# A change to a kernel

A Trainium2 kernel in raw Bass. Each change is traced through the code before it is run; then its result is given, and at the end why.

## The inputs

From the reference program:

~~~python
D_MODEL = 1024
BATCH = 1
SEQ = 256
DEPTH = 1
PLE_DIM = 256
EPS = 1e-6
SSD_HEADS = 16
SSD_HEAD_DIM = 64
SSD_INNER = SSD_HEADS * SSD_HEAD_DIM
SSD_GROUPS = 2
SSD_STATE = 64
SSD_CONV = 4
SSD_CHUNK = 128
SSD_CONV_CH = SSD_INNER + 2 * SSD_GROUPS * SSD_STATE
ATT_HEADS = 16
ATT_HEAD_DIM = 64
ATT_INNER = ATT_HEADS * ATT_HEAD_DIM
MOBA_BLOCK = 256
MOBA_TOPK = 3
MOBA_QCHUNK = 16
ROPE_THETA = 10000.0
IN_SPLITS = (SSD_INNER, SSD_CONV_CH, SSD_HEADS, ATT_INNER, ATT_INNER, ATT_INNER, D_MODEL, D_MODEL)
IN_WIDTH = 7440
N_GROUPS = 4
EXPERTS_PER_GROUP = 8
TOPK_IN_GROUP = 2
D_EXPERT = 256
HY_WIDTH = 512
HY_ORDER = 2
SHORT_CONV = 3
FILTER_EMB = 33
FILTER_HIDDEN = 64
DECAY_TARGET = 1e-2
FAST_DECAY = 0.3
SLOW_DECAY = 1.5
MIN_DECAY = math.log(DECAY_TARGET) / SLOW_DECAY
MAX_DECAY = math.log(DECAY_TARGET) / FAST_DECAY
MLA_HEADS = 8
QK_NOPE = 64
QK_ROPE = 32
QK_DIM = QK_NOPE + QK_ROPE
V_DIM = 64
Q_LORA = 384
KV_LORA = 256
ATTN_WIDTH = MLA_HEADS * V_DIM
def setup_inputs(seed=0):
    out = dict(first_inputs(seed))
    for name, value in second_inputs(seed + 1).items():
        if name != "x":
            out[name + "_2"] = value
    return out
def setup_inputs(seed=0):
    import zlib
    import numpy as np
    out = dict(_drawn_inputs(seed))
    spreads = {}
    factors = {'b_router_group': 8.0,
     'b_router_expert': 3.567,
     'ple_norm_w': 6.897,
     'g_norm_2': 8.0,
     'b_gate_2': 8.0,
     'b_short_2': 8.0,
     'b_f1_2': 8.0,
     'freq_1_2': 8.0,
     'b_f2_2': 8.0,
     'freq_2_2': 8.0,
     'hy_bias_2': 3.079,
     'g_cq_2': 64.0,
     'g_ckv_2': 64.0,
     'g_qn_2': 64.0,
     'g_kn_2': 64.0}
    for name, (base, spread) in spreads.items():
        noise = np.random.default_rng([zlib.crc32(name.encode()), seed]).standard_normal(out[name].shape)
        drawn = base * np.exp(spread * noise) if base else spread * noise
        out[name] = __import__('jax').numpy.asarray(drawn.astype(out[name].dtype))
    for name, factor in factors.items():
        out[name] = (out[name] * factor).astype(out[name].dtype)
    return out
~~~

## The kernel

This version passes the check below. Parts that the changes do not touch are left out, as marked.

~~~python
import math
from contextlib import ExitStack
import numpy as np
import concourse.bass as bass
from concourse import mybir
F32 = mybir.dt.float32
F32R = mybir.dt.float32r
I32 = mybir.dt.int32
U32 = mybir.dt.uint32
ALU = mybir.AluOpType
ACT = mybir.ActivationFunctionType
AX = mybir.AxisListType
# ... lines 13 to 28 left out
CONSTS2 = [("fc", 256), ("fs", 256), ("ic", 256), ("is_", 256), ("cos2", 32), ("sin2", 32), ("fc1", 256), ("fs1", 256),
           ("decay", 1024), ("zT", 256)]
def constants():
# ... lines 32 to 49 left out
    te, th = t[turned], th[:128]
    two["fc"] = tile(np.cos(te[:, None] * th[None, :]))
    two["fs"] = tile(-np.sin(te[:, None] * th[None, :]))
    two["fc1"] = tile(np.cos((te[:, None] + 1) * th[None, :]))
    two["fs1"] = tile(np.sin((te[:, None] + 1) * th[None, :]))
    two["ic"] = np.cos(th[:, None] * te[None, :]) / 256.0
    two["is_"] = -np.sin(th[:, None] * te[None, :]) / 256.0
    tt = np.linspace(0.0, 1.0, L)[:, None]
# ... lines 58 to 71 left out
    cat = lambda spec, d: np.concatenate([d[n] for n, _ in spec], axis=1).astype(np.float32)
    return cat(CONSTS, one), cat(CONSTS1, one), cat(CONSTS2, two), three.astype(np.float32)
class Each(list):
    pass
# ... lines 76 to 79 left out
class Queue:
    def __init__(self, sem):
        self.sem, self.n, self.ops, self.seen = sem, 0, [], {}
    def do(self, fn, *after, inc=1):
# ... lines 84 to 97 left out
        return (self.sem, self.n)
# ... lines 99 to 104 left out
        self.do(fn, after, inc=0)
    def emit(self, eng):
        for waits, fn, inc in self.ops:
# ... lines 108 to 112 left out
            if inc:
                ins.then_inc(self.sem, 1)
def program(nc, A, out):
    ctx = ExitStack()
    with ctx:
        sem = lambda name: ctx.enter_context(nc.semaphore(name))
        sb = lambda name, shape, dt=F32: ctx.enter_context(nc.sbuf_tensor(name, shape, dt))
        PE, AC, DV, PO = (Queue(sem(n)) for n in ("s_pe", "s_act", "s_dve", "s_pool"))
        sp_ops = []
        shared = (("WH", [128, NSPLIT, SLOT], F32R), ("WL", [128, NSPLIT, SLOT], F32R), ("HDh", [128, 1280], F32R),
                  ("HDl", [128, 1280], F32R), ("arena", [128, 18944], F32), ("cv_", [128, 1024], F32),
                  ("sg_", [128, 1024], F32), ("XN", [128, 2, D], F32))
        with ExitStack() as other:
            WHf, WLf, HDhf, HDlf, arena_r, cv_r, sg_r, XN_r = (
                other.enter_context(nc.sbuf_tensor(n + "o", shape, F32 if dt is F32R else F32R))
                for n, shape, dt in shared)
        WH, WL, HDh, HDl, arena, cv_, sg_, XN = (sb(n, shape, dt) for n, shape, dt in shared)
# ... lines 130 to 135 left out
        c1 = sb("c1", [128, sum(n for _, n in CONSTS + CONSTS1)])
        C = {}
        o = 0
        for n, w in CONSTS + CONSTS1:
            C[n] = c1[:, o:o + w]
# ... lines 141 to 143 left out
        def sm(*shape, dt=F32, parts=128):
# ... lines 145 to 147 left out
            assert spos[0] <= 1472
# ... lines 149 to 154 left out
        bfree = [[] for _ in range(8)]
# ... lines 156 to 161 left out
        def bank():
            i = bset[0][bpos[0] % len(bset[0])]
            bpos[0] += 1
            return take(i)
        def dma(q, dst, src, s, *after):
            fn = lambda e: e.dma_start(dst, src)
            if q is None:
                sp_ops.append((list(after), fn, s))
            else:
                q.do(lambda e: e.dma_start(dst, src).then_inc(s, 16), *after, inc=0)
        groups = {}
        def load(group, dst, src, *after, q=None):
            if group not in groups:
                groups[group] = [sem("d_" + group), 0]
            g = groups[group]
            dma(q, dst, src, g[0], *after)
# ... lines 178 to 181 left out
        d_raw = [sem(f"d_w{i}") for i in range(len(raws))]
# ... lines 183 to 211 left out
        def planned_expert(e_):
            vs = [w[e_].rearrange("(p c) n -> p c n", c=8) for w in (wg, wu)]
            for a in (0, 4):
                entry((wg, e_, a), [(v[:, a:a + 4, :], 256 * j) for j, v in enumerate(vs)], 4, 512, nsplit=NSPLIT - 1)
# ... lines 216 to 230 left out
        def ahead():
            while len(split) < len(order):
# ... lines 233 to 242 left out
                th = AC.do(lambda e, hi=hi, rv=rv: e.activation(hi, rv, ACT.Copy), d["arrived"], room)
                tl = DV.do(lambda e, hi=hi, lo=lo, rv=rv: e.tensor_tensor(lo, rv, hi.bitcast(F32), ALU.subtract), th,
# ... lines 245 to 249 left out
        def wslot(w, c0, a):
            ahead()
            key = plan[order[taken[0]]]["key"]
            assert key[0] is w and key[1:] == (c0, a), (key[1:], c0, a)
# ... lines 254 to 267 left out
        for t_ in range(2):
            load("x", X[:, t_, :], xr[:, t_, :])
        load("c0", c1[:, 0:128], cst0, q=AC)
        anw, mnw, pnw, gnw, snw = (sm(8) for _ in range(5))
# ... lines 272 to 277 left out
        gqn, gkn = sm(96), sm(96)
# ... lines 279 to 282 left out
        load("c1", c1[:, 128:], cst1, q=AC)
        load("anw", anw, pc(A["attn_norm_w"], 8), q=AC)
        ident = C["ident"]
        flip = [0]
        def mm(out_, lhsT, rhs, start, stop, *after, inc=0):
            return PE.do(lambda e: e.matmul(out_, lhsT, rhs, start=start, stop=stop, skip_group_check=True),
                         *after, inc=inc)
        def tp(out_, in_, *after, inc=0):
            k = in_.shape[0]
            return PE.do(lambda e: e.transpose(out_, in_, ident[0:k, 0:k]), *after, loaded("c0"), inc=inc)
        def act(out_, in_, f, *after, **kw):
            return AC.do(lambda e: e.activation(out_, in_, f, **kw), *after)
# ... lines 295 to 298 left out
        def tt(out_, a, b, op, *after):
            return DV.do(lambda e: e.tensor_tensor(out_, a, b, op), *after)
# ... lines 301 to 309 left out
        def mm3(out_, l, r, start, stop, *after, inc=0):
            mm(out_, l[0], r[0], start, False, *after)
            mm(out_, l[1], r[0], False, False)
            return mm(out_, l[0], r[1], False, stop, inc=inc)
        def gemm(lhs, tiles, n, after, n0=0):
            kc = len(tiles)
            bk = [bank() for _ in range(2)]
            for c, (w, wt, last) in enumerate(tiles):
# ... lines 318 to 325 left out
        def products(lhs, weight, n, after, then, turned=False):
# ... lines 327 to 329 left out
            for c in range(kc):
# ... lines 331 to 343 left out
                yield
                if c % per == min(1, per - 1) or c == kc - 1:
                    ahead()
        def step(n):
            while n and fills:
                if next(fills[0], 0) == 0:
                    fills.pop(0)
                else:
                    n -= 1
        def fill_project(w, c0, dst, col, f, toks, lhs, kc, after, *more, n=512, turned=False):
            def then(bk, tok):
                for t_ in range(2):
                    k = act(dst[:, t_, col:col + n], bk[t_][1][:, 0:n], f, tok, *more)
                    free(bk[t_], k)
                    toks.append(k)
            fills.append(products(lhs, (w, kc, c0, c0 + n), n, after, then, turned))
        def channels(w, c0, width, after):
            per = SLOT // width
            bk = [bank() for _ in range(0, width, 128)]
            toks = [None] * len(bk)
            for c in range(8):
# ... lines 365 to 367 left out
                for j in range(0, width, 128):
# ... lines 369 to 374 left out
                    toks[i] = tok
# ... lines 376 to 379 left out
            return list(zip(bk, toks))
        def free(b, *toks):
            bfree[b[0]] = list(toks)
        st = [sm(8) for _ in range(2)]
        stn = [0]
        def rms_scale(parts, width, *after, junk, prev=None):
            stn[0] ^= 1
            ss = st[stn[0]][:, 0:len(parts)]
            toks = []
            for i, a in enumerate(parts):
                if i % 2 == 0:
                    toks.append(act(junk[i], a, ACT.Square, *after, prev, accum_out=ss[:, i:i + 1]))
                else:
                    j, s_, a_ = junk[i], ss[:, i:i + 1], a
                    toks.append(DV.do(lambda e, j=j, s_=s_, a_=a_: e.tensor_tensor_reduce(
                        j, a_, a_, 1.0, 0.0, ALU.mult, ALU.add, s_), *after, prev))
            t = ts(ss, ss, 1.0 / width, EPS, ALU.mult, ALU.add, toks)
            n = len(parts)
            mh = C["mhalf"][:, 0:n]
            t = PO.do(lambda e: e.tensor_tensor(ss, ss, mh, ALU.pow), t, loaded("c1"))
            return ss, t
        def transposed(dst, src, kc, w, *after, dfree=None, turned=False):
            toks = Each()
            for c0 in range(0, kc, 2):
                b = bank()
                m = min(2, kc - c0)
                for c in range(c0, c0 + m):
                    for t in range(2):
                        o_ = (c - c0) * 256
                        cut = slice(o_ + t, o_ + t + 255, 2) if turned else slice(o_ + t * 128, o_ + t * 128 + 128)
                        tok = tp(b[1][:, cut], src(t)[:, c:c + (127 * kc) + 1:kc], *after, b[2],
# ... lines 411 to 414 left out
                if w is None:
                    k = act(hi, ps, ACT.Copy, tok, dfree)
                    ev += [tt(lo, ps, hi.bitcast(F32), ALU.subtract, k)] * m
                else:
                    for j in range(m):
                        k = act(hi[:, j, :], ps[:, j, :], ACT.Copy, tok, dfree, scale=w[:, c0 + j:c0 + j + 1])
                    for j in range(m):
                        ev.append(stt(lo[:, j, :], ps[:, j, :], w[:, c0 + j:c0 + j + 1], hi[:, j, :].bitcast(F32),
                                      ALU.mult, ALU.subtract, k))
                free(b, *ev)
                toks += ev
            return toks
        def rms_rows(src, *after, nfree=None):
            sc, t = rms_scale([src[:, 0, :], src[:, 1, :]], D, *after, nfree, junk=[XN[:, 0, :], XN[:, 1, :]])
            return [act(XN[:, 0, :], src[:, 0, :], ACT.Copy, t, scale=sc[:, 0:1]),
                    ts(XN[:, 1, :], src[:, 1, :], sc[:, 1:2], None, ALU.mult, None, t)]
        def rows_T(w, *after, hfree=None):
            return transposed(HT, lambda t_: XN[:, t_, :], 8, w, *after, dfree=hfree)
        def sin_of(dst, ang, n, r, quarter, *after):
            t = ts(n, ang, 1.0 / TWO_PI, 0.25 if quarter else 0.0, ALU.mult, ALU.add, *after)
            t = ts(n, n, MAGIC, None, ALU.add, None, t)
            t = ts(n, n, MAGIC, None, ALU.subtract, None, t)
# ... lines 437 to 480 left out
        for t_ in range(2):
# ... lines 482 to 499 left out
        load("late", gqn, bc(A["g_qn_2"]))
        load("late", gkn, bc(A["g_kn_2"]))
        for i, n in enumerate(("b_f1_2", "freq_1_2", "b_f2_2", "freq_2_2")):
# ... lines 503 to 506 left out
        b = bank()
# ... lines 508 to 518 left out
        ta = [ts(ang[:, i, :], C["invf"], posf[:, i:i + 1], None, ALU.mult, None, t, loaded("c1")) for i in range(2)]
# ... lines 520 to 535 left out
        XD = XN
# ... lines 537 to 543 left out
        for q0, q1 in ((1024, 1536), (1536, 2048), (2048, 2320)):
            got = channels(w_in, q0, q1 - q0, t_h)
            ahead()
            for j, (b, tok) in list(enumerate(got))[::-1 if len(got) == 3 else 1]:
# ... lines 548 to 563 left out
        def project_rope(c0, dst, col, toks, dfree=None):
# ... lines 565 to 567 left out
            for t_ in range(2):
# ... lines 569 to 578 left out
                c_ = tt(rt[2], x2, co, ALU.mult, tok, t_cos, f_)
                d_ = tt(rt[3], x1, si, ALU.mult, tok, t_sin, f_)
                free(bk[t_], d_)
                e_ = tt(ov[:, :, 0:32], rt[0], rt[1], ALU.subtract, a, b_, dfree)
                g_ = tt(ov[:, :, 32:64], rt[2], rt[3], ALU.add, c_, d_, dfree)
                rfree[t_] = g_
                toks += [e_, g_]
        def project(w, c0, dst, col, f, toks, lhs, kc, after, *more, n=512):
# ... lines 587 to 589 left out
            for t_ in range(2):
# ... lines 591 to 595 left out
                toks.append(k)
        project_rope(2320 + 0, Q, 0, t_q)
        project_rope(3344 + 0, K, 0, t_k)
        dt_b = bank()
        for t_ in range(2):
# ... lines 601 to 607 left out
        k2 = stt(e1, m1, -2.0, dt, ALU.mult, ALU.add, k, m)
        k2 = act(e1, e1, ACT.Exp, k2)
        t_ea = act(alog, alog, ACT.Exp, loaded("early"))
        k3 = ts(u1, e1, 1.0, None, ALU.add, None, k2)
        k4 = act(dt, u1, ACT.Ln, k3, m, k2)
        d1, r1 = sm(2, 16), sm(2, 16)
        k5 = ts(d1, u1, 1.0, None, ALU.subtract, None, k3)
        k5 = tt(d1, e1, d1, ALU.subtract, k5)
# ... lines 616 to 623 left out
        for t_ in range(2):
            for j0 in (0, 4):
                b = bank()
# ... lines 627 to 633 left out
        b = bank()
        tok = tp(b[1][:, 0:128], XBC[:, 8, 0:128], t_xbc[8], b[2], inc=1)
# ... lines 636 to 638 left out
        b = bank()
        for t_ in range(2):
            mm(b[1][:, t_ * 16:t_ * 16 + 16], C["tri"], dA[:, t_, :], True, True, t_dA, b[2], loaded("c1"))
        tok = mm(b[1][:, 32:48], C["ones"][:, 0:1].to_broadcast([128, 128]), dA[:, 0, :], True, True, inc=1)
        t_ac = DV.do(lambda e, b=b: e.tensor_copy(Ac, b[1][:, 0:32].rearrange("p (t h) -> p t h", t=2)), tok)
        k = tt(dec, b[1][:, 32:48], Ac[:, 0, :], ALU.subtract, tok, t_ac)
# ... lines 645 to 656 left out
        for g in range(2):
            b = bank()
            for t_ in range(2):
                tok = mm(b[1][:, t_ * 128:t_ * 128 + 128], XBC[g * 64:g * 64 + 64, 8, t_ * 128:t_ * 128 + 128],
# ... lines 661 to 665 left out
        for g in range(2):
            b = bank()
            tok = mm(b[1][:, :], BN, XE[:, g * 512:g * 512 + 512], True, True, t_bn, t_xe, b[2], inc=1)
# ... lines 669 to 672 left out
        def heads_T(dst, src, after, toks):
            for j0 in range(0, 8, 2):
                b = bank()
                for j in (j0, j0 + 1):
                    for t_ in range(2):
                        o_ = (j - j0) * 256 + t_ * 128
                        tok = tp(b[1][:, o_:o_ + 128], src[:, t_, j * 128:j * 128 + 128], after, b[2],
# ... lines 680 to 682 left out
                toks.append(k)
# ... lines 684 to 686 left out
        t_wr = tt(WR[1][:, :, :], wr[:, :, :], WR[0][:, :, :].bitcast(F32), ALU.subtract, k)
# ... lines 688 to 694 left out
        def scores(h):
            j, of, s = h // 2, (h % 2) * 64, h % 4
            b = bank()
            mm(b[1][:, 0:128], QT[of:of + 64, j, 0:128], KT[of:of + 64, j, 0:128], True, True, t_qt, t_kt, b[2])
            tok = mm(b[1][:, 128:384], QT[of:of + 64, j, 128:256], KT[of:of + 64, j, 0:256], True, True, inc=1)
            sv = S_sb[:, s, 0:384]
            k = tt(sv, b[1][:, 0:384], C["matt"], ALU.add, tok, sfree[s])
# ... lines 702 to 710 left out
        def weights_T(h):
            s = h % 4
            b = bank()
# ... lines 714 to 718 left out
        def values(h):
# ... lines 720 to 723 left out
            mm(obk[0][1][:, hc:hc + 64], pv[:, 0:128], V[:, 0, h * 64:h * 64 + 64], True, True, k, t_v, obk[0][2])
            mm(obk[1][1][:, hc:hc + 64], pv[:, 128:256], V[:, 0, h * 64:h * 64 + 64], True, False, obk[1][2])
            tok = mm(obk[1][1][:, hc:hc + 64], pv[:, 256:384], V[:, 1, h * 64:h * 64 + 64], False, True, inc=1)
# ... lines 727 to 738 left out
        for h in range(19):
            if h < 16:
                scores(h)
            step(1)
# ... lines 743 to 746 left out
        step(99)
        t_att = (PE.sem, PE.n)
# ... lines 749 to 754 left out
        for t_ in range(2):
            sub = []
            for h0 in range(0, 16, 4):
                b = bank()
                for h in range(h0, h0 + 4):
                    lh = dA[:, t_, h:h + 1].to_broadcast([128, 128])
                    tok = mm(b[1][:, (h - h0) * 128:(h - h0) * 128 + 128], lh, C["tri"], True, True, t_dA, b[2],
                             inc=(h == h0 + 3))
                ks = [stt(LM[:, h, :], b[1][:, (h - h0) * 128:(h - h0) * 128 + 128], Ac[:, t_, h:h + 1], C["mneg"],
                          ALU.subtract, ALU.add, tok, t_ac, lfree) for h in range(h0, h0 + 4)]
                free(b, ks[-1])
                step(3)
                sub.append(act(LM[:, h0:h0 + 4, :], LM[:, h0:h0 + 4, :], ACT.Exp, ks[-1]))
            for g in range(2):
# ... lines 769 to 771 left out
                b = bank()
                step(2)
                for h in range(8 * g, 8 * g + 8):
                    tok = mm(b[1][:, (h - 8 * g) * 64:(h - 8 * g) * 64 + 64], LM[:, h, :],
# ... lines 776 to 782 left out
                if t_ == 1:
                    b = bank()
                    tok = mm(b[1][:, :], XBC[g * 64:g * 64 + 64, 9, 128:256], PV[g * 64:g * 64 + 64, :], True, True,
# ... lines 786 to 793 left out
        step(99)
# ... lines 795 to 797 left out
        t_oT = transposed(HT, lambda t_: O[:, t_, :], 8, None, t_o, dfree=t_g)
        parts = [Y[:, t_, g * 512:g * 512 + 512] for t_ in range(2) for g in range(2)]
        junk = [XN[:, t_, g * 512:g * 512 + 512] for t_ in range(2) for g in range(2)]
# ... lines 801 to 803 left out
        for i in range(2):
# ... lines 805 to 811 left out
            if i == 0:
                t_yT = transposed(YT, lambda t_: XN[:, t_, :], 8, snw, t_yn, loaded("late"), dfree=[t_y, t_o])
# ... lines 814 to 821 left out
        t_mT = transposed(HT, lambda t_: MG[:, t_, :], 8, None, t_mg, dfree=[(PE.sem, PE.n)])
# ... lines 823 to 834 left out
        t_h = rows_T(mnw, t_n, loaded("late"), hfree=[(PE.sem, PE.n)])
        t_b1 = [t_x, t_mg, t_y, t_qt, t_kt, t_mT]
        iota64, II = arena[:, 18880:18944], HDf[1][:, 1024:1088]
        load("c3", iota64, cst3[:, 0:64], t_b1, q=AC)
        load("c3", II, cst3[:, 64:128], q=AC)
        XNh = arena_r[:, 0:2048].rearrange("p (t d) -> p t d", t=2)
        XNl = XN_r
        t_xh = act(XNh[:, :, :], XN[:, :, :], ACT.Copy, t_n, t_b1)
        t_xl = tt(XNl[:, :, :], XN[:, :, :], XNh[:, :, :].bitcast(F32), ALU.subtract, t_xh, t_h)
        t_zero = DV.do(lambda e: e.memset(rt_[:, 1024:1792], 0.0), t_b1)
        b = bank()
# ... lines 846 to 851 left out
        b = bank()
        for t_ in range(2):
# ... lines 854 to 863 left out
        assert spos[0] <= mark
# ... lines 865 to 867 left out
        def route(t_):
            k = DV.do(lambda e, t_=t_: e.tensor_copy(g8[:, t_, 0:4], lg[:, t_, 0:4]), t_lg, tm)
            yield
            k = DV.do(lambda e, t_=t_: e.max(gm[:, t_, :], g8[:, t_, :]), k)
            yield
            k1 = DV.do(lambda e, t_=t_: e.max_index(gi[:, t_, :], gm[:, t_, :], g8[:, t_, :]), k)
            yield
            k1 = DV.do(lambda e, t_=t_: e.tensor_copy(gf[:, t_, :], gi[:, t_, :]), k1)
            yield
            koh = ts(goh[:, t_, :], C["iota"][:, 0:4], gf[:, t_, 0:1], None, ALU.is_equal, None, k1)
            yield
            k = ts(ge[:, t_, :], lg[:, t_, 0:4], gm[:, t_, 0:1], None, ALU.subtract, None, k)
            yield
            k = act(ge[:, t_, :], ge[:, t_, :], ACT.Exp, k, accum_out=gs_[:, t_:t_ + 1])
            yield
            kg = DV.do(lambda e, t_=t_: e.reciprocal(gs_[:, t_:t_ + 1], gs_[:, t_:t_ + 1]), k)
            yield
# ... lines 885 to 887 left out
            yield
            k = tt(es[:, t_, 0:16], es[:, t_, 0:16], es[:, t_, 16:32], ALU.add, k)
            yield
            k = tt(e8[:, t_, :], es[:, t_, 0:8], es[:, t_, 8:16], ALU.add, k)
            yield
            k = DV.do(lambda e, t_=t_: e.max(em[:, t_, :], e8[:, t_, :]), k)
            yield
            k1 = DV.do(lambda e, t_=t_: e.max_index(ei[:, t_, :], em[:, t_, :], e8[:, t_, :]), k)
            yield
            k1 = DV.do(lambda e, t_=t_: e.tensor_copy(ef[:, t_, :], ei[:, t_, :]), k1)
            yield
            ka = ts(o1[:, t_, :], C["iota"], ef[:, t_, 0:1], None, ALU.is_equal, None, k1)
            yield
            kb = ts(o2[:, t_, :], C["iota"], ef[:, t_, 1:2], None, ALU.is_equal, None, k1)
            yield
            k = ts(w1[:, t_, 1:2], em[:, t_, 1:2], em[:, t_, 0:1], None, ALU.subtract, None, k)
            yield
            k = act(w1[:, t_, 1:2], w1[:, t_, 1:2], ACT.Exp, k)
            yield
            k2 = ts(w1[:, t_, 0:1], w1[:, t_, 1:2], 1.0, None, ALU.add, None, k)
            yield
            k2 = DV.do(lambda e, t_=t_: e.reciprocal(w1[:, t_, 0:1], w1[:, t_, 0:1]), k2)
            yield
            k2 = tt(w1[:, t_, 1:2], w1[:, t_, 1:2], w1[:, t_, 0:1], ALU.mult, k2)
            yield
            k2 = ts(w1[:, t_, :], w1[:, t_, :], gs_[:, t_:t_ + 1], None, ALU.mult, None, k2, kg)
            yield
            k = ts(o1[:, t_, :], o1[:, t_, :], w1[:, t_, 0:1], None, ALU.mult, None, ka, k2)
            yield
            k = stt(o1[:, t_, :], o2[:, t_, :], w1[:, t_, 1:2], o1[:, t_, :], ALU.mult, ALU.add, k, kb)
            yield
# ... lines 919 to 921 left out
            yield
        both = [route(0), route(1)]
        while both:
            both = [g for g in both if next(g, 0) is None]
# ... lines 926 to 936 left out
        b = bank()
        one = C["ones"][:, 0:1].to_broadcast([128, 128])
        mm(b[1][:, 0:32], C["tri"], sel[:, 0, :], True, True, k, b[2])
        mm(b[1][:, 32:64], one, sel[:, 0, :], True, False)
        tok = mm(b[1][:, 32:64], C["tri"], sel[:, 1, :], False, True, inc=1)
        k = tt(sel, b[1][:, 0:64].rearrange("p (t e) -> p t e", t=2), sel, ALU.mult, tok)
        free(b, k)
        t_slot = ts(slot, sel, 1.0, None, ALU.subtract, None, k)
# ... lines 945 to 947 left out
        b = bank()
        tok = mm(b[1][0:1, 0:1], any_, C["ones"][:, 0:1], True, True, k, b[2], inc=1)
# ... lines 950 to 953 left out
        assert sum(w for _, w in CONSTS2) <= 4416
        o = 0
        for n, w in CONSTS2:
            C[n] = c2[:, o:o + w]
            o += w
        C1 = 10752 + sum(w for _, w in CONSTS2[:6])
# ... lines 960 to 962 left out
        KR = arena[:, 4096:6144].rearrange("p (f d) -> p f d", f=2)
        KI = arena[:, 6144:8192].rearrange("p (f d) -> p f d", f=2)
# ... lines 965 to 978 left out
        SG = sg_[:, :].rearrange("p (a l) -> p a l", a=2)
# ... lines 980 to 987 left out
        def gather(q, j):
            b = bank()
            for c in (2 * j, 2 * j + 1):
                for t in range(2):
                    for x in (XNh, XNl):
                        tok = mm(b[1][:, (c % 2) * 256:(c % 2) * 256 + 256], x[:, t, c:c + 1017:8],
# ... lines 994 to 999 left out
            for c in (2 * j, 2 * j + 1):
                ps = b[1][:, (c % 2) * 256:(c % 2) * 256 + 256].rearrange("p (e l) -> p e l", e=4)
                k = stt(XG[q % 2][:, c, :, 64:128], ps, mnw[:, c:c + 1], XG[q % 2][:, c, :, 0:64].bitcast(F32),
                        ALU.mult, ALU.subtract, k, prev)
            free(b, k)
            t_xg[q] = k
        def slots(q):
            b = bank()
# ... lines 1008 to 1016 left out
            b = bank()
            for a in range(2):
                for t in range(2):
                    tok = mm(b[1][:, 2 * a:2 * a + 2], pv[:, t, 2 * a:2 * a + 2, :].rearrange("p e l -> p (e l)"),
                             comb[:, t, 4 * q + 2 * a:4 * q + 2 * a + 2], t == 0, t == 1, t_P[q], t_comb, b[2],
                             inc=(a == 1 and t == 1))
            for p0 in (0, 64):
                o_, i_ = cs[p0:p0 + 64, 2 * q:2 * q + 2], b[1][p0:p0 + 64, p0 // 64:p0 // 64 + 3:2]
                k = DV.do(lambda e, o_=o_, i_=i_: e.tensor_copy(o_, i_), tok)
            free(b, k)
            t_cs[q] = k
        def first(e_):
            b = bank()
            for a in range(2):
                pair, wt = wslot(wg, e_, 4 * a)
                for j in range(4):
                    for w in pair:
                        tok = mm(b[1][:, :], XG[(e_ // 4) % 2][:, 4 * a + j, e_ % 4, :], w[:, j, :],
# ... lines 1035 to 1042 left out
        def hidden(e_):
            b = bank()
            for j in range(4):
                o_ = 256 * (j // 2) + j % 2
                tok = mm(b[1][:, 64 * j:64 * j + 64], GU[e_ % 2][:, o_:o_ + 255:2], II, True, True, t_gc[e_],
# ... lines 1048 to 1050 left out
            o_ = 128 * (e_ % 2)
            t_hid[e_] = tt(HID[(e_ // 2) % 2][:, :, o_:o_ + 64], su.rearrange("p (c l) -> p c l", c=2),
                           b[1][:, 128:256].rearrange("p (c l) -> p c l", c=2), ALU.mult, k, t_zero, downed.get(e_ - 4))
            free(b, t_hid[e_])
        def down(e_):
            i = direct.pop(0)
            w, o_ = raw_view(plan[i]), 64 * (e_ % 2)
            for c in range(2):
                for h in range(2):
                    tok = mm(yb[h][1][:, :], HID[(e_ // 2) % 2][:, c, o_:o_ + 128], w[:, c, 512 * h:512 * h + 512],
# ... lines 1061 to 1064 left out
            if e_ % 2:
                a = e_ // 2
                yfree_[:] = []
                for h in range(2):
# ... lines 1069 to 1071 left out
                    yfree_.append(stt(YL[:, sl], yb[h][1][:, :], cs[:, a:a + 1], YH[:, sl].bitcast(F32), ALU.mult,
                                      ALU.subtract, k, scattered.get(a - 1)))
                t_y2[a] = list(yfree_)
        def scatter(a):
            for t in range(2):
                for h in range(2):
                    for y in (YH, YL):
                        tok = mm(acc[2 * t + h][1][:, :], PTt[(a // 2) % 2][:, a % 2, t * 128:t * 128 + 128],
# ... lines 1080 to 1083 left out
        def filter_columns():
            b = bank()
# ... lines 1086 to 1089 left out
        def filter_layer(wgt, src, bcol, fcol, *after):
            b = bank()
            tok = mm(b[1][0:64, 0:256], wgt, src, True, True, *after, b[2], inc=1)
# ... lines 1093 to 1096 left out
        def kernels(n):
            t_, i = n // 4, n % 4
            b = bank()
            tok = mm(b[1][:, :], FH[:, 1, t_ * 128:t_ * 128 + 128], FW[:, i * 512:i * 512 + 512], True, True, t_fh,
                     loaded("filt"), b[2], inc=1)
            kv = KF[:, t_, i * 512:i * 512 + 512]
            k = tt(kv, b[1][:, :], C["decay"][:, t_ * 512:t_ * 512 + 512], ALU.mult, tok, loaded("c2"), t_gu[27])
# ... lines 1104 to 1108 left out
        direct = [i for i, d in enumerate(plan) if d["buf"] >= NRAW]
# ... lines 1110 to 1113 left out
        acc, yb = [bank() for _ in range(4)], [bank() for _ in range(2)]
# ... lines 1115 to 1118 left out
        for e_ in range(34):
# ... lines 1120 to 1136 left out
            if e_ == 11:
                t_fh = filter_layer(f1[:, :], C["zT"][0:33, :], 0, 1, loaded("c2"), loaded("filt"), t_fh, t_b1)
            if e_ == 15:
                t_fh = filter_layer(f2[:, :], FH[:, 1, :], 2, 3, t_fh)
            if e_ == 27:
                load("hyb", hyb, A["hy_bias_2"].rearrange("a o n -> a (o n)"), t_gu[27], q=AC)
# ... lines 1143 to 1145 left out
        tok = scattered[15]
        t_x = []
        for t_ in range(2):
# ... lines 1149 to 1157 left out
        t_moe = [(PE.sem, PE.n), (DV.sem, DV.n), (AC.sem, AC.n)]
        main = PE, AC, DV
        PE, AC, DV = (Queue(sem(n)) for n in ("s_pe2", "s_act2", "s_dve2"))
# ... lines 1161 to 1165 left out
        for e_ in range(32):
            for j, w in enumerate((wg, wu)):
                load("fb", FGU[:, :, 256 * j:256 * j + 256], w[e_].rearrange("(p c) n -> p c n", c=8), pe_, t_moe, q=AC)
            load("fb", FD, wd[e_].rearrange("(p c) n -> p c n", c=2), pe_, t_moe, q=AC)
            for j in range(2):
                for f in range(2):
                    for c in range(8):
                        for p_ in range(2):
                            o_ = 256 * j + f
                            tok = mm(banks[j][:, 256 * f:256 * f + 256], FGU[:, c, o_:o_ + 255:2], HTf[p_][:, c, :],
                                     c == 0 and p_ == 0, c == 7 and p_ == 1, loaded("fb"), t_moe, dv_,
                                     inc=(f == 1 and c == 7 and p_ == 1))
            k = act(FSU, banks[0][:, :].rearrange("p (f l) -> p f l", f=2), ACT.Silu, tok, dv_, t_moe)
            k = tt(FHID, FSU, banks[1][:, :].rearrange("p (f l) -> p f l", f=2), ALU.mult, k, pe_, t_moe)
            for t in range(2):
                for h in range(2):
                    for c in range(2):
                        pe_ = mm(banks[2 + 2 * t + h][:, :], FHID[:, c, t * 128:t * 128 + 128],
                                 FD[:, c, 512 * h:512 * h + 512], c == 0, c == 1, k, inc=(t == 1 and h == 1 and c == 1))
            for t in range(2):
                for h in range(2):
                    xv = X[:, t, 512 * h:512 * h + 512]
                    dv_ = stt(xv, banks[2 + 2 * t + h][:, :], over[:, t, e_:e_ + 1], xv, ALU.mult, ALU.add, pe_, dv_)
        section = PE, AC, DV
        PE, AC, DV = main
        ends = [(q.sem, q.n) for q in section]
        for q, more in zip(main, section):
            more.pause(ends)
            q.branch(flag[0:1, :], t_flag, more)
        t_ks = []
        def spectra():
            for dst, m0, m1_ in ((KR, "fc", "fc1"), (KI, "fs", "fs1")):
                for o_ in range(2):
                    bk = [bank(), bank()]
                    for i, b in enumerate(bk):
                        for mat, half, t_ in ((m0, 0, i), (m1_, 1, 1 - i)):
# ... lines 1202 to 1207 stand in the diff
        def mirrored(d0, d1, bk, odd, *after):
            k = act(d0, bk[0][1][:, :], ACT.Copy, *after)
            free(bk[0], k)
            if odd:
                k = tt(d1, bk[1][1][:, :], d0, ALU.subtract, k, *after)
            else:
                k = tt(d1, d0, bk[1][1][:, :], ALU.subtract, k, *after)
            k = tt(d0, d0, bk[1][1][:, :], ALU.add, k)
            free(bk[1], k)
            return k
        fills.append(spectra())
        t_pT = transposed(PT_, lambda t_: PN[:, t_, :], 2, None, loaded("filt"), dfree=t_moe)
        t_px = []
        step(1)
        for i in range(2):
            project(wpl, 512 * i, PX, 512 * i, None, t_px, PT_, 2, t_pT,
                    t_moe)
        t_n = rms_rows(X, t_x, nfree=t_moe)
        step(2)
        t_h = rows_T(pnw, t_n, loaded("late"), hfree=t_moe)
        step(1)
        t_x = []
        for i in range(2):
            bk, tok = gemm(HT, wtiles(wpg, 8, 512 * i, 512 * i + 512), 512, t_h)
            for t_ in range(2):
                cs = slice(512 * i, 512 * i + 512)
                sv = SG[:, t_, :]
                k = act(sv, bk[t_][1][:, :], ACT.Sigmoid, tok, t_x)
                free(bk[t_], k)
                k = tt(sv, sv, PX[:, t_, cs], ALU.mult, k, t_px)
                t_x.append(tt(X[:, t_, cs], X[:, t_, cs], sv, ALU.add, k, t_h))
            ahead()
        sc, t = rms_scale([X[:, 0, :], X[:, 1, :]], D, t_x, t_h, junk=[XN[:, 0, :], XN[:, 1, :]])
# ... lines 1241 to 1243 left out
        step(99)
        t_h = rows_T(gnw, t_n, loaded("late"), hfree=[(PE.sem, PE.n)])
        U = arena[:, 0:3072].rearrange("p (t i d) -> p t i d", t=2, i=3)
        t_free2 = [t_x, t_ks]
        CQ = arena[:, 16704:17472].rearrange("p (t d) -> p t d", t=2)
        CK = arena[:, 17472:18048].rearrange("p (t d) -> p t d", t=2)
        ZH = arena[:, 3072:4096].rearrange("p (t d) -> p t d", t=2)
        t_zh, t_cq, t_ck, t_za = [], [], [], []
        bset[0], fset[0] = list(range(6)), [6, 7]
        fill_project(w2, 2048, CQ, 0, ACT.Copy, t_cq, HT, 8, t_h, t_free2, n=384)
        fill_project(w2, 2432, CK, 0, ACT.Copy, t_ck, HT, 8, t_h, t_free2, n=288)
        fill_project(w2, 1536, ZH, 0, ACT.Silu, t_zh, HT, 8, t_h, t_free2, turned=True)
        tiles_at = [conv[:, g, :] for g in range(4)] + [XN[:, g // 4, (g % 4) * 256:(g % 4) * 256 + 256] for g in range(8)]
        t_u, t_tr = [[], [], []], []
        def conv_T(i):
            for t_ in range(2):
                b = bank()
# ... lines 1261 to 1263 left out
                k = copy(U[:, t_, i, :], b[1][:, :], tok, t_free2)
                free(b, k)
                t_u[i].append(k)
                t_tr.append(tok)
        t_cv = []
        for i in range(3):
            for j, (b, tok) in enumerate(channels(w2, 512 * i, 512, t_h)):
# ... lines 1271 to 1278 left out
            step(8 if i < 2 else 5)
            if i:
                conv_T(i - 1)
        KQ = arena[:, 8192:9728].rearrange("p (t d) -> p t d", t=2)
        V2 = arena[:, 9728:10752].rearrange("p (t d) -> p t d", t=2)
        KK = arena[:, 15168:16704].rearrange("p (t d) -> p t d", t=2)
        QH = arena[0:96, 16704:17216].rearrange("p (s l) -> p s l", s=2)
        KH = arena[0:96, 17216:17728].rearrange("p (s l) -> p s l", s=2)
        CQT = tuple(x[:, 0:768].rearrange("p (c l) -> p c l", c=3) for x in HD_)
        CKT = tuple(x[:, 768:1280].rearrange("p (c l) -> p c l", c=2) for x in HD_)
        UT = tuple(x[:, 0:1024].rearrange("p (c l) -> p c l", c=4) for x in HD_)
        OT2 = tuple(x[:, 0:4, :] for x in HT)
        G1 = arena[:, C1:C1 + 2048].rearrange("p (t d) -> p t d", t=2)
        G2 = arena[:, 4096:6144].rearrange("p (t d) -> p t d", t=2)
        ZA = rt_[:, 0:1024].rearrange("p (t d) -> p t d", t=2)
        O2 = rt_[:, 1024:2048].rearrange("p (t d) -> p t d", t=2)
        bgr = A["b_gate_2"].rearrange("a n -> (a n)")
        for t_ in range(2):
            load("bg", G1[:, t_, :], bgr[0:D].partition_broadcast(128), t_free2, t_kf, q=AC)
        t_g1 = []
        def fill_gate(i):
            def then(bk, tok):
                G = (G1, G2)[i // 2]
                for t_ in range(2):
                    gv = G[:, t_, (i % 2) * 512:(i % 2) * 512 + 512]
                    k = tt(gv, bk[t_][1][:, :], gv, ALU.add, tok, loaded("bg" if i < 2 else "bg2"))
                    free(bk[t_], k)
                    t_g1.append(act(gv, gv, ACT.Sigmoid, k))
            fills.append(products(HT, (w2, 8, 3232 + 512 * i, 3744 + 512 * i), 512, t_h, then))
        parts = [CQ[:, 0, :], CQ[:, 1, :]]
        jk = [sg_[:, 0:384], sg_[:, 384:768]]
        sc, t = rms_scale(parts, 384, t_cq, t_h, junk=jk)
        k0 = [ts(parts[i], parts[i], sc[:, i:i + 1], None, ALU.mult, None, t) for i in range(2)]
        parts = [CK[:, 0, 0:256], CK[:, 1, 0:256]]
        jk2 = [jk[0][:, 0:256], jk[1][:, 0:256]]
        sc, t = rms_scale(parts, 256, t_ck, t_h, junk=jk2, prev=k0)
# ... lines 1315 to 1320 stand in the diff
        t_kq, t_kk, t_v2 = [], [], []
# ... lines 1322 to 1327 stand in the diff
                ps = bk[t_][1][:, :].rearrange("p (h d) -> p h d", d=128)
                on = turn()
                ka = copy(h8(KK[:, t_, 384 * i:384 * i + 384], 96)[:, :, 0:64], ps[:, :, 0:64], tok, t_free2, on=on)
                kb = copy(h8(V2[:, t_, 256 * i:256 * i + 256], 64), ps[:, :, 64:128], tok, t_free2, on=on)
                free(bk[t_], ka, kb)
# ... lines 1333 to 1338 stand in the diff
                CK[:, t_, 256:288].unsqueeze(1).to_broadcast([128, 8, 32])), t_ck, t_free2))
        sq = arena[:, 16704:18240].rearrange("p (t d) -> p t d", t=2)
        hs8 = [sm(2, 8), sm(2, 8)]
        mh8 = sm(2, 8)
        tmh = DV.do(lambda e: e.memset(mh8, -0.5))
        t_qk = []
        t16 = [conv[:, i, :].rearrange("p (t h d) -> p t h d", t=2, h=8) for i in range(4)]
        sqfree = [None]
        def head_scale(src, toks, hs):
            sv = src.rearrange("p t (h d) -> p (t h) d", d=96)
            sqv = sq.rearrange("p t (h d) -> p (t h) d", d=96)
            hsv = hs.rearrange("p t h -> p (t h)")
            k = act(sqv, sv, ACT.Square, toks, t_kk, t_ckT, t_cqT, sqfree[0])
            k = DV.do(lambda e: e.tensor_reduce(hsv, sqv, AX.X, ALU.add), k)
            sqfree[0] = k
            k = ts(hs, hs, 1.0 / 96, EPS, ALU.mult, ALU.add, k)
            return PO.do(lambda e: e.tensor_tensor(hs, hs, mh8, ALU.pow), k, tmh)
        def head_norm(src, gn, hs, k):
            sv = src.rearrange("p t (h d) -> p (t h) d", d=96)
            hsv = hs.rearrange("p t h -> p (t h)")
            k = tt(sv, sv, hsv.unsqueeze(2).to_broadcast([128, 16, 96]), ALU.mult, k)
            gv = gn.unsqueeze(1).to_broadcast([128, 16, 96])
            return PO.do(lambda e: e.tensor_tensor(sv, sv, gv, ALU.mult), k, loaded("late"))
        def head_turn(src, k):
            for t_ in range(2):
                r = h8(src[:, t_, :], 96)
                x1, x2 = r[:, :, 64:80], r[:, :, 80:96]
                co = C["cos2"][:, t_ * 16:t_ * 16 + 16].unsqueeze(1).to_broadcast([128, 8, 16])
                si = C["sin2"][:, t_ * 16:t_ * 16 + 16].unsqueeze(1).to_broadcast([128, 8, 16])
                rv = [t16[i][:, t_, :, :] for i in range(4)]
                a = tt(rv[0], x1, co, ALU.mult, k, t_qk, t_tr)
                b_ = tt(rv[1], x2, si, ALU.mult, k, t_qk)
                c_ = tt(rv[2], x1, si, ALU.mult, k, t_qk)
                d_ = tt(rv[3], x2, co, ALU.mult, k, t_qk)
# ... lines 1373 to 1431 stand in the diff
        t_uT = transposed(UT, lambda t_: U[:, t_, 2, :], 4, None, t_uz, dfree=[t_kq, t_kk, t_v2], turned=True)
        step(99)
        t_m2 = [None] * 4
        fill_gate(2)
        fill_gate(3)
        def fill_branch(i):
            def then(bk, tok):
                for t_ in range(2):
                    cs_ = slice(512 * i, 512 * i + 512)
                    k = tt(G1[:, t_, cs_], bk[t_][1][:, :], G1[:, t_, cs_], ALU.mult, tok, t_g1)
                    free(bk[t_], k)
                    t_m2[2 * i + t_] = k
            fills.append(products(UT, (whn, 4, 512 * i, 512 * i + 512), 512, t_uT, then))
        fill_branch(0)
        fill_branch(1)
        scl = 1.0 / math.sqrt(96.0)
        t_o2 = []
        S_sb = XN.rearrange("p t (a l) -> p (t a) l", a=2)
        P_T = [a[:, o:o + 512] for a in (sg_, cv_) for o in (0, 512)]
        sfree, pfree = [[t_uz, (PE.sem, PE.n)]] * 4, [[t_uz, t_qk]] * 4
        bset[0] = list(range(4))
        obk = [take(4), take(5)]
        qfree = [[t_qk, (DV.sem, DV.n), (AC.sem, AC.n)]] * 2
        t_hd, t_ex, t_pt = {}, {}, {}
        def heads_T(h):
            s, b = h % 2, bank()
            for i, sr in enumerate((KQ, KK)):
                for t_ in range(2):
                    tok = tp(b[1][0:96, i * 256 + t_ * 128:i * 256 + t_ * 128 + 128], sr[:, t_, h * 96:h * 96 + 96],
                             t_qk, b[2], inc=(i == 1 and t_ == 1))
            ka = copy(QH[:, s, :], b[1][0:96, 0:256], tok, qfree[s], on=1)
            t_hd[h] = copy(KH[:, s, :], b[1][0:96, 256:512], tok, qfree[s], on=1)
            free(b, ka, t_hd[h])
        def scores2(h):
            s, b = h % 2, bank()
            for t_ in range(2):
                tok = mm(b[1][:, t_ * 256:t_ * 256 + 256], QH[:, s, t_ * 128:t_ * 128 + 128], KH[:, s, :], True, True,
# ... lines 1469 to 1478 left out
        def weights2_T(h):
            s, b = h % 4, bank()
# ... lines 1481 to 1485 left out
        def values2(h):
            s = h % 4
            for t_ in range(2):
                for kk in range(2):
                    tok = mm(obk[t_][1][:, h * 64:h * 64 + 64], P_T[s][:, t_ * 256 + kk * 128:t_ * 256 + kk * 128 + 128],
# ... lines 1491 to 1494 left out
        for h in range(11):
            if h < 8:
                heads_T(h)
            step(1)
            if 1 <= h <= 8:
                scores2(h - 1)
            step(1)
# ... lines 1502 to 1505 left out
        step(99)
        for t_ in range(2):
# ... lines 1508 to 1514 left out
        t_oT = transposed(OT2, lambda t_: O2[:, t_, :], 4, None, t_o2, dfree=[(PE.sem, PE.n)])
# ... lines 1516 to 1523 left out
        t_mT = transposed(HT, lambda t_: G1[:, t_, :], 8, None, t_m2, dfree=[(PE.sem, PE.n)])
        t_x = []
        s_out = sem("s_out")
# ... lines 1527 to 1535 left out
        def _(e):
# ... lines 1537 to 1549 left out
        def _(e):
            PE.emit(e)
        @block.scalar
        def _(e):
            AC.emit(e)
        @block.vector
        def _(e):
            DV.emit(e)
        @block.gpsimd
        def _(e):
# ... lines 1560 to 1581 left out
~~~

## The check

Each version is built for the chip and then run in the instruction-level simulator with its race detector on. The run must end, and the outputs must be finite and agree with the reference within bounds. A version can fail by a data race, a semaphore race, a deadlock, NaN or inf, wrong values, a read of memory that it has not written, or a refusal by the build. The simulator fills memory that was never written with NaN and refuses most reads of bytes that still belong to an earlier tile.

## Change 1, to the kernel above

~~~diff
--- before.py
+++ after.py
@@ -1202,6 +1202,8 @@
                             tok = mm(b[1][:, :], C[mat][:, t_ * 128:t_ * 128 + 128],
                                      KF[:, t_, (2 * o_ + half) * 512:(2 * o_ + half) * 512 + 512], half == 0, half == 1,
                                      t_kf, b[2], inc=(half == 1))
+                        if i == 0:
+                            yield
                     t_ks.append(mirrored(dst[:, 0, o_ * 512:o_ * 512 + 512], dst[:, 1, o_ * 512:o_ * 512 + 512], bk,
                                          dst is KI, tok, t_moe))
                     yield
@@ -1315,6 +1317,57 @@
         k1 = [ts(parts[i], parts[i], sc[:, i:i + 1], None, ALU.mult, None, t) for i in range(2)]
         conv_T(2)
         step(99)
+        YR = XN[:, 0, :].rearrange("p (f d) -> p f d", f=2)
+        YI = XN[:, 1, :].rearrange("p (f d) -> p f d", f=2)
+        UF = [SG[:, 0, :], SG[:, 1, :], arena[:, 13888:14400], arena[:, 14400:14912]]
+        assert C1 + 2048 <= 13888
+        folded, t_inv = [], []
+        def forward(src, t_src):
+            bk = [[bank(), bank()], [bank(), bank()]]
+            for i, mat in enumerate(("fc", "fs")):
+                for t_ in range(2):
+                    tok = mm(bk[i][t_][1][:, :], C[mat][:, t_ * 128:t_ * 128 + 128], src(t_), True, True, t_src,
+                             bk[i][t_][2], inc=(t_ == 1))
+            return bk, tok
+        def multiplied(o_, bk, tok, dfree):
+            k0 = mirrored(UF[0], UF[1], bk[0], False, tok, dfree)
+            k1 = mirrored(UF[2], UF[3], bk[1], True, tok, dfree)
+            yield
+            for f in range(2):
+                kr, ki = KR[:, f, o_ * 512:o_ * 512 + 512], KI[:, f, o_ * 512:o_ * 512 + 512]
+                ur, ui = UF[f], UF[2 + f]
+                a = tt(YR[:, f, :], ur, kr, ALU.mult, k0, k1, t_ks, dfree)
+                c_ = tt(YI[:, f, :], ur, ki, ALU.mult, k0)
+                k = tt(ur, ui, ki, ALU.mult, a, c_, k1)
+                yield
+                t0 = tt(YR[:, f, :], YR[:, f, :], ur, ALU.subtract, k)
+                k = tt(ui, ui, kr, ALU.mult, k)
+                t1 = tt(YI[:, f, :], YI[:, f, :], ui, ALU.add, k)
+                yield
+            k = tt(UF[0], YR[:, 0, :], YR[:, 1, :], ALU.add, t0, t1)
+            te = tt(UF[1], YI[:, 0, :], YI[:, 1, :], ALU.subtract, k)
+            yield
+            k = tt(YR[:, 1, :], YR[:, 0, :], YR[:, 1, :], ALU.subtract, k)
+            to = tt(YI[:, 1, :], YI[:, 0, :], YI[:, 1, :], ALU.add, k, te)
+            folded[:] = [(UF[0], UF[1], te), (YR[:, 1, :], YI[:, 1, :], to)]
+            yield
+        def inverse(o_):
+            toks = []
+            for t_ in range(2):
+                b = bank()
+                yr, yi, k = folded[t_]
+                mm(b[1][:, :], C["ic"][:, t_ * 128:t_ * 128 + 128], yr, True, False, k, b[2])
+                tok = mm(b[1][:, :], C["is_"][:, t_ * 128:t_ * 128 + 128], yi, False, True, inc=1)
+                uv = U[:, t_, 1 + o_, :]
+                k = tt(uv, b[1][:, :], uv, ALU.mult, tok, t_u[1 + o_])
+                free(b, k)
+                if o_ == 1:
+                    k = tt(uv, uv, ZH[:, t_, :], ALU.mult, k, t_zh)
+                toks.append(k)
+            t_inv[:] = [tok]
+            return toks
+        bk, tok = forward(lambda t_: U[:, t_, 0, :], t_u[0])
+        conv0 = multiplied(0, bk, tok, [(DV.sem, DV.n), (AC.sem, AC.n), (PE.sem, PE.n)])
         t_cqT = transposed(CQT, lambda t_: CQ[:, t_, :], 3, gcq, k0, loaded("late"), dfree=t_px)
         t_ckT = transposed(CKT, lambda t_: CK[:, t_, 0:256], 2, gckv, k1, loaded("late"), dfree=t_px)
         h8 = lambda a, d: a.rearrange("p (h d) -> p h d", d=d)
@@ -1322,6 +1375,8 @@
         for i in range(2):
             project(wuq, 384 * i, KQ, 384 * i, None, t_kq, CQT, 3, t_cqT,
                     t_free2, n=384)
+            next(conv0)
+            next(conv0)
         for i in range(2):
             bk, tok = gemm(CKT, wtiles(wukv, 2, 512 * i, 512 * i + 512), 512, t_ckT)
             for t_ in range(2):
@@ -1333,6 +1388,9 @@
                 t_kk.append(ka)
                 t_v2.append(kb)
             ahead()
+            next(conv0)
+        for _ in conv0:
+            pass
         for t_ in range(2):
             t_kk.append(DV.do(lambda e, t_=t_: e.tensor_copy(
                 h8(KK[:, t_, :], 96)[:, :, 64:96],
@@ -1373,59 +1431,21 @@
                 e_ = tt(x1, rv[0], rv[1], ALU.subtract, a, b_, c_, d_)
                 t_qk.extend([e_, tt(x2, rv[2], rv[3], ALU.add, e_)])
         t_hq, t_hk = head_scale(KQ, t_kq, hs8[0]), head_scale(KK, t_kk, hs8[1])
-        YR = XN[:, 0, :].rearrange("p (f d) -> p f d", f=2)
-        YI = XN[:, 1, :].rearrange("p (f d) -> p f d", f=2)
-        src, t_src = (lambda t_: U[:, t_, 0, :]), t_u[0]
-        yfree = [(DV.sem, DV.n), (AC.sem, AC.n), (PE.sem, PE.n)]
         fill_project(w2, 2720, ZA, 0, ACT.Silu, t_za, HT, 8, t_h, t_free2)
         fill_gate(0)
         fill_gate(1)
-        UF = [SG[:, 0, :], SG[:, 1, :], arena[:, 13888:14400], arena[:, 14400:14912]]
-        assert C1 + 2048 <= 13888
-        for o_ in range(2):
-            t_uf = []
-            for i, mat in enumerate(("fc", "fs")):
-                bk = [bank(), bank()]
-                for t_ in range(2):
-                    tok = mm(bk[t_][1][:, :], C[mat][:, t_ * 128:t_ * 128 + 128], src(t_), True, True, t_src,
-                             bk[t_][2], inc=1)
-                t_uf.append(mirrored(UF[2 * i], UF[2 * i + 1], bk, i == 1, tok, yfree))
-            for f in range(2):
-                kr, ki = KR[:, f, o_ * 512:o_ * 512 + 512], KI[:, f, o_ * 512:o_ * 512 + 512]
-                ur, ui = UF[f], UF[2 + f]
-                a = tt(YR[:, f, :], ur, kr, ALU.mult, t_uf, t_ks, yfree)
-                c_ = tt(YI[:, f, :], ur, ki, ALU.mult, t_uf)
-                k = tt(ur, ui, ki, ALU.mult, a, c_)
-                k1 = tt(YR[:, f, :], YR[:, f, :], ur, ALU.subtract, k)
-                k = tt(ui, ui, kr, ALU.mult, k)
-                k2 = tt(YI[:, f, :], YI[:, f, :], ui, ALU.add, k)
-            k = tt(UF[0], YR[:, 0, :], YR[:, 1, :], ALU.add, k1, k2)
-            t_ye = tt(UF[1], YI[:, 0, :], YI[:, 1, :], ALU.subtract, k)
-            k = tt(YR[:, 1, :], YR[:, 0, :], YR[:, 1, :], ALU.subtract, k)
-            t_yo = tt(YI[:, 1, :], YI[:, 0, :], YI[:, 1, :], ALU.add, k, t_ye)
-            folded = ((UF[0], UF[1], t_ye), (YR[:, 1, :], YI[:, 1, :], t_yo))
-            step(9 if o_ == 0 else 4)
-            if o_ == 0:
-                t_hq, t_hk = head_norm(KQ, gqn, hs8[0], t_hq), head_norm(KK, gkn, hs8[1], t_hk)
-            else:
-                head_turn(KQ, t_hq)
-                step(3)
-                head_turn(KK, t_hk)
-            t_src = []
-            for t_ in range(2):
-                b = bank()
-                for i, mat in enumerate(("ic", "is_")):
-                    tok = mm(b[1][:, :], C[mat][:, t_ * 128:t_ * 128 + 128], folded[t_][i], i == 0, i == 1,
-                             folded[t_][2], b[2], inc=(i == 1))
-                uv = U[:, t_, 1 + o_, :]
-                k = tt(uv, b[1][:, :], uv, ALU.mult, tok, t_u[1 + o_])
-                free(b, k)
-                if o_ == 1:
-                    k = tt(uv, uv, ZH[:, t_, :], ALU.mult, k, t_zh)
-                t_src.append(k)
-            yfree = [(PE.sem, PE.n)]
-            step(4 if o_ == 0 else 2)
-            src = (lambda t_, o_=o_: U[:, t_, 1 + o_, :])
+        step(3)
+        t_src = inverse(0)
+        t_hq, t_hk = head_norm(KQ, gqn, hs8[0], t_hq), head_norm(KK, gkn, hs8[1], t_hk)
+        bk, tok = forward(lambda t_: U[:, t_, 1, :], t_src)
+        for _ in multiplied(1, bk, tok, t_inv):
+            pass
+        step(9)
+        head_turn(KQ, t_hq)
+        step(3)
+        t_src = inverse(1)
+        head_turn(KK, t_hk)
+        step(4)
         t_uz = t_src
         for t_ in range(2):
             load("bg2", G2[:, t_, :], bgr[D:2 * D].partition_broadcast(128), t_uz, q=AC)
~~~

### Trace

1. The diff, in order.
   - Hunk 1: `spectra` gets `if i == 0: yield` between the matmuls of its two banks, so a pair of banks is held across a yield.
   - Hunk 2: `YR`, `YI` (in `XN`) and `UF` (in `sg_` and arena 13888:14912) move up. `forward`, `multiplied`, `inverse` and `t_inv` are new. `forward` for order 0 is issued before the `CQT` and `CKT` transposes; `conv0` is a generator.
   - Hunks 3 and 4: `next(conv0)` is called twice after each `project` and once after each `wukv` gemm, then `conv0` is drained.
   - Hunk 5: the old loop goes; order 0's inverse and all of order 1 are issued through the new functions, with new `step` counts.

2. Hunk 1. Can the held pair be taken again before it is freed? `step(1)` stops with a pair held (positions q, q+1). Two `project` calls follow; by `gemm`'s `bk = [bank() for _ in range(2)]` each gemm takes two, so q+2 to q+5. `step(2)` first finishes that pair, then takes and holds the next. `rows_T` takes four banks (`range(0, 8, 2)`), and `step(1)` finishes the held pair. That is two held plus four taken, which fits a rotation of six or eight. The `bset` in force there is in left-out lines, so nothing is charged here. The yielded None is not 0, so `step` still counts it.

3. Space for `UF`. `CONSTS2` up to `sin2` sums to 4*256 + 64 = 1088, so `C1` = 11840 and G1 ends at 13888, where `UF[2]` begins. `UF[3]` ends at 14912, below KK at 15168. `jk` lies in `sg_`, as `UF[0]` and `UF[1]` do; its writers are earlier on AC and DV. The list passed to `multiplied` holds `(DV.sem, DV.n), (AC.sem, AC.n), (PE.sem, PE.n)`, taken after `conv_T(2)`, the norms and `forward`. `XN` as a source of the convolution is covered by the PE entry. These bytes are ordered.

4. When does `multiplied(0, ...)` run its body? It contains `yield`, so the call only makes a generator. The reads of the forward banks stand in `k0 = mirrored(UF[0], UF[1], bk[0], False, tok, dfree)` and in the `k1` line after it. They enter the AC and DV queues only at the first `next(conv0)`, which is after the first `project(wuq, ...)`. So `free` is not called on the four banks before that point either.

5. Banks by hand. `bset[0], fset[0] = list(range(6)), [6, 7]` is in force, and `bank()` takes `bset[0][bpos[0] % len(bset[0])]` and adds one, with no test for a bank still in use. Let the rotation stand at p:
   - `forward`: `[[bank(), bank()], [bank(), bank()]]` takes p, p+1 (cos), p+2, p+3 (sin).
   - `transposed(CQT, ..., 3, ...)`: c0 = 0 and 2, takes p+4 and p+5.
   - `transposed(CKT, ..., 2, ...)`: c0 = 0, takes p+6, which is p modulo 6.
   - first `project`: its gemm takes p+1 and p+2.
   - only now does `next(conv0)` read p, p+1, p+2 and p+3.

6. Is the reuse held back by a wait? The transposes wait on `b[2]`. `bfree[b[0]] = list(toks)` is written by `free`, and no free for the forward use exists yet, so no token of `mirrored` can be in `b[2]`. The body of `take` is left out, but it cannot wait on instructions not yet created. A check in it that refuses a taken bank is not visible. The PE therefore runs forward into p, then the CKT transposes into p. TensorE matmuls start and complete in program order, as the Trainium skill states on TensorE, so the overwrite is certain.

7. What does `mirrored` then read? The CKT tile is m = 2, 512 columns, so all of bank p holds transposed CK. Bank p+1 holds 384 columns of the KQ product and old columns 384:511; p+2 the same for the second token tile. Only p+3 is intact. All of it is written and finite. UF[0], UF[1] and UF[2], UF[3] come out wrong, hence YR, YI and `folded`, the first inverse, and `U[:, t_, 1, :]`, which feeds order 1 and in the end `whn`'s branch of the output.

8. Could a larger rotation save it? With eight banks the calls before the first `next` are 4 + 2 + 1 + 2 = 9, so p is still overwritten. The finding does not depend on six.

9. Is it also a race? AC's read of p stands after AC's own CKT copies `k = act(hi[:, j, :], ...)`, which wait for the transposes' token, so that write is ordered before the wrong read. For p+1 and p+2, the engine of `project`'s copy is in left-out lines; if AC takes one of the two copies, it has waited for the gemm. One pair stays open in the printed lines: DV's `stt(lo...)` reads of p for CKT and AC's later `mirrored` read of the same p. These are two reads of one bank by two engines; the Trainium skill on PSUM counts read against read as a collision. It needs DV to lag behind a whole gemm, so it is possible rather than certain.

10. Later reuse. The next taker of p is the first `wukv` gemm (p+5, p+6); the second `project` ahead of it takes p+3, whose free holds a DV token later than both `stt` tokens, so the free that `mirrored` overwrote costs no order. The second `wukv` gemm takes p+1 and p+2, freed by `mirrored` by then.

11. Hunk 5. The old `yfree = [(PE.sem, PE.n)]` becomes `t_inv`, the token of the last inverse matmul; `multiplied(1, bk, tok, t_inv)` passes it to both `mirrored` calls and to the write of YR. Here the generator is drained at once, so its four banks are read before others are taken. Order 1 reads `U[:, t_, 1, :]` with `t_src`, and `inverse(1)` waits on the tokens in `folded`. `conv0` has seven yields against six `next` calls, and the drain finishes it.

12. Weighing. The certain fault is order 0's forward result: three of its four banks are overwritten before their readers are issued. Nothing there gives NaN or a stall in the printed lines. The read-read collision on p depends on timing, and a refusal by `take` on a line not printed. The forecast is that the run ends with finite outputs that disagree with the reference.

Verdict before the run: it gives wrong values (chance of passing: 5 in 100).

### Result

The version failed with a data race.

~~~text
PsumBankConflict: PSUM bank conflict (core 0): Activation READ(pb1) and the earlier DVE READ(pb1) both use PSUM bank 1, partitions 0-31, and nothing orders them: the earlier instruction is DVE instruction #779 and engine Activation is only synchronized with DVE instructions through #777.
Prior Instruction I-10677 : DVE TensorScalarPtr out=[dt.float32r@HDl_set+1024:[[1280, 128], [1, 256]]] in=[dt.float32@pb1_set+256:[[512, 128], [1, 256]], dt.float32@small_set+130:[[1472, 128], [1, 1]], dt.float32@HDh_set+1024:[[1280, 128], [1, 256]]] op0=AluOpType.mult reverse0=False op1=AluOpType.subtract reverse1=False apply_transpose=False is_tensor_scalar_addr=False is_scalar_tensor_tensor=True is_tensor_tensor_scan=False negate_second_output=False  update:S[s_dve]++1
Current Instruction I-8633 : ACT Activation wait:S[s_dve]>=765 out=[dt.float32@sg__set:[[1024, 128], [1, 512]]] in=[dt.float32@pb1_set:[[512, 128], [1, 512]], 0, 1, 0] func=ActivationFunctionType.Copy  update:S[s_act]++1
~~~

## Trying a fix

Step 9 found this pair, on the reuse counted in step 5. `pb1` is its bank p: DVE #779 (I-10677) is CKT's second `stt(lo...)`, and Activation's I-8633 is the late `mirrored` read, synchronized only through #777. Both `mirrored` calls must be queued before another `bank()`.

~~~diff
--- before.py
+++ after.py
@@ -1369,4 +1369,5 @@
         bk, tok = forward(lambda t_: U[:, t_, 0, :], t_u[0])
         conv0 = multiplied(0, bk, tok, [(DV.sem, DV.n), (AC.sem, AC.n), (PE.sem, PE.n)])
+        next(conv0)
         t_cqT = transposed(CQT, lambda t_: CQ[:, t_, :], 3, gcq, k0, loaded("late"), dfree=t_px)
         t_ckT = transposed(CKT, lambda t_: CK[:, t_, 0:256], 2, gckv, k1, loaded("late"), dfree=t_px)
~~~

The added `next(conv0)` queues both `mirrored` calls and frees all four banks before the CQT and CKT transposes take any, so later takers receive the right tokens. The generator has seven yields; one new and six old `next` calls meet exactly those, and the drain ends it without `StopIteration`. `dfree` already covers the UF bytes. The risk left is a second fault in the moved order 1 or in left-out lines, which the printed waits make small. Chance of passing: 88 in 100.

The patched version passed the check.

The check passes, so the reported conflict is gone; the patched version was not run on a chip. The patch cures the overwrite too, since the readers are queued and the banks freed first. "before another `bank()`" asks too much: `CQT` takes only p+4 and p+5, so before `CKT`'s take would do. Given up is the delay of the first `mirrored` pair past the transposes and the first `project`; the six later calls stay.

## Why change 1 failed

A bank of the rotation may be taken again only after its readers are queued and their tokens are stored in `bfree`, because `bank()` tests nothing and `b[2]` carries only what was stored there. The old loop kept this by calling `mirrored` straight after each pair's matmuls.

A chip would be harmed whatever the timing, because `mirrored` would read banks that already hold later products. If the two reported reads also overlapped, then by the Trainium skill on PSUM, ScalarE and VectorE reads of one bank and quadrant raise an error and mostly return wrong data.

The trace in hindsight. Steps 4 to 7 found the cause, and step 9 named the reported pair. It went wrong in adding "possible rather than certain" because DV would have to lag, and step 12 ranked wrong values first on that ground. The check asks whether anything orders the two accesses, not whether they are likely to overlap.

The printed waits pointed to the answer: the `dfree` of `mirrored(UF[0], UF[1], bk[0], False, tok, dfree)` is fixed before `t_ckT` is created, so it carries no token of those `stt` instructions. The `project` in between is passed `t_cqT`, not `t_ckT`, and by the message no left-out line orders the two either. An unordered pair therefore stands in the program itself and stops the run before any output is compared.

The wrong values forecast in step 7 do follow from the overwrite, but no run shows them. The counts of steps 5, 8 and 11 hold.

To carry over. When a generator delays the reads of PSUM banks taken from a rotation, count the takes between taking a bank and the `next` that queues its reads. If a bank comes round again before its reader is queued, the version is wrong, because the tokens that the new user waits on cannot include the reader's. To forecast which failure the check reports, compare the waits of the delayed reader with the new user's accesses on the other engines, and take an unordered pair as a race that the check reports, however unlikely the overlap.
